# A change to a kernel

A Trainium2 kernel in Tile. Each change is traced through the code before it is run; then its result is given, and at the end why.

## The inputs

From the reference program:

~~~python
D_MODEL = 2048
BATCH = 1
SEQ = 512
DEPTH = 1
CHUNK = 64
Q_BLOCK = 128
SB_HEADS = 8
SB_HEAD_DIM = 128
D_SB = SB_HEADS * SB_HEAD_DIM
D_CONV = D_MODEL // 2
CONV_WIDTH = 31
D_FF = 4 * D_MODEL
EPS = 1e-6
IN_SPLITS = (D_SB, D_SB, D_SB, D_CONV, D_CONV, D_MODEL, D_MODEL)
D_IN = sum(IN_SPLITS)
kernel_name = "stickbreak_conformer_gated_hybrid"
_drawn_inputs = setup_inputs
def setup_inputs(seed: int = 0) -> dict:
    key = jax.random.key(seed)
    ks = jax.random.split(key, 17)
    L = DEPTH
    nrm = lambda k, shape, fan_in: jax.random.normal(k, shape, jnp.float32) * (fan_in ** -0.5)
    gain = lambda k, shape: 1.0 + 0.02 * jax.random.normal(k, shape, jnp.float32)
    small = lambda k, shape: 0.02 * jax.random.normal(k, shape, jnp.float32)
    return {
        "x": jax.random.normal(ks[0], (BATCH, SEQ, D_MODEL), jnp.float32),
        "g_pre_mix": gain(ks[1], (L, D_MODEL)),
        "w_in": nrm(ks[2], (L, D_MODEL, D_IN), D_MODEL),
        "b_in": small(ks[3], (L, D_IN)),
        "w_dw": nrm(ks[4], (L, CONV_WIDTH, D_CONV), CONV_WIDTH),
        "b_dw": small(ks[5], (L, D_CONV)),
        "g_conv_ln": gain(ks[6], (L, D_CONV)),
        "b_conv_ln": small(ks[7], (L, D_CONV)),
        "w_sb_out": nrm(ks[8], (L, D_SB, D_MODEL), D_SB),
        "w_conv_out": nrm(ks[9], (L, D_CONV, D_MODEL), D_CONV),
        "w_o": nrm(ks[10], (L, D_MODEL, D_MODEL), D_MODEL),
        "g_post_mix": gain(ks[11], (L, D_MODEL)),
        "g_pre_mlp": gain(ks[12], (L, D_MODEL)),
        "w_up": nrm(ks[13], (L, D_MODEL, D_FF), D_MODEL),
        "w_down": nrm(ks[14], (L, D_FF, D_MODEL), D_FF),
        "g_post_mlp": gain(ks[15], (L, D_MODEL)),
    }
def setup_inputs(seed=0):
    import zlib
    import numpy as np
    out = dict(_drawn_inputs(seed))
    spreads = {}
    factors = {'g_pre_mix': 2.985,
     'g_conv_ln': 15.006,
     'b_conv_ln': 15.854,
     'g_post_mix': 10.698,
     'g_pre_mlp': 42.163,
     'g_post_mlp': 55.548,
     'b_in': 4.075,
     'b_dw': 5.563}
    for name, (base, spread) in spreads.items():
        noise = np.random.default_rng([zlib.crc32(name.encode()), seed]).standard_normal(out[name].shape)
        drawn = base * np.exp(spread * noise) if base else spread * noise
        out[name] = __import__('jax').numpy.asarray(drawn.astype(out[name].dtype))
    for name, factor in factors.items():
        out[name] = (out[name] * factor).astype(out[name].dtype)
    return out
~~~

## The kernel

This version passes the check below. Lines that stand in the diff are not repeated here, as marked.

~~~python
import math
from contextlib import ExitStack
import concourse.bass as bass
import concourse.tile as tile
from concourse import mybir
from concourse._compat import with_exitstack
F32 = mybir.dt.float32
F32R = mybir.dt.float32r
AF = mybir.ActivationFunctionType
ALU = mybir.AluOpType
P = 128
D = 2048
T = 512
KT = D // P
H = 8
DC = 1024
CW = 31
DFF = 8192
EPS = 1e-6
HALF = 8
AHEAD = 1000
WARM = 8
NF = DFF // P
_COLS = {}
_n = 0
for _name, _w in (
    ("g_pre", 16), ("b_q", 8), ("b_k", 8), ("b_a", 8), ("b_b", 8), ("b_gs", 16), ("b_gc", 16),
    ("w_dw", 8 * CW), ("b_dw", 8), ("g_ln", 8), ("b_ln", 8), ("g_post", 16), ("g_pre2", 16),
):
    _COLS[_name] = _n
    _n += _w
NCOL = _n
@with_exitstack
def block_kernel(ctx: ExitStack, tc: tile.TileContext, xT, w_qkgg, w_v, b_v, par, w_sb, w_cv, w_o, w_up, w_dn, g_post2, out):
    nc = tc.nc
# ... lines 36 to 47 stand in the diff
        return rpool.tile([P, T], dt, tag="e", bufs=4, name=name)
    def pg(name):
        return psg.tile([P, T], F32, tag="pg", name=name)
    def pa(name):
        return psa.tile([P, T], F32, tag="pa", name=name)
    def f32(ap):
        return ap.bitcast(F32)
    def split(hi, lo, src):
        S.activation(hi, src, AF.Copy)
        V.tensor_tensor(out=lo, in0=src, in1=f32(hi), op=ALU.subtract)
    def load_w(src, name):
        with tc.high_priority(offset=AHEAD):
            raw = wpool.tile([P, HALF * P], F32, tag="raw", name=f"raw_{name}")
            nc.sync.dma_start(raw, src)
            hi = wpool.tile([P, HALF * P], F32R, tag="whi", name=f"whi_{name}")
            lo = wpool.tile([P, HALF * P], F32R, tag="wlo", name=f"wlo_{name}")
            split(hi, lo, raw)
        return hi, lo
    def mm3(ps, wh, wl, xh, xl, start, stop):
        PE.matmul(ps, lhsT=wh, rhs=xh, start=start, stop=False)
        PE.matmul(ps, lhsT=wh, rhs=xl, start=False, stop=False)
        PE.matmul(ps, lhsT=wl, rhs=xh, start=False, stop=stop)
    def strip(name, halves, X, bank=pg):
        ps = bank(f"ps_{name}")
        n = len(halves) * HALF
        for i, src in enumerate(halves):
            wh, wl = load_w(src, f"{name}_{i}")
            for k in range(HALF):
                kt = i * HALF + k
                cs = slice(k * P, (k + 1) * P)
                mm3(ps, wh[:, cs], wl[:, cs], X[kt][0], X[kt][1], kt == 0, kt == n - 1)
        return ps
    def strip_in(i, X):
        return strip(f"in{i}", [w_qkgg[i, 0], w_qkgg[i, 1]], X)
    par_sb = cpool.tile([P, NCOL], F32, name="par_sb")
    nc.scalar.dma_start(par_sb[:, :KT], par[:, :KT])
    nc.scalar.dma_start(par_sb[:, KT:], par[:, KT:])
    def col(name, i=0):
        c = _COLS[name] + i
        return par_sb[:, c:c + 1]
    cst = cpool.tile([P, P], F32, name="cst")
    V.memset(cst, 1.0)
    ones = cpool.tile([P, P], F32R, name="ones")
    V.tensor_copy(ones, cst)
    zero = rpool.tile([P, P], F32, tag="dg", bufs=3, name="zero")
    V.memset(zero, 0.0)
    never = cpool.tile([P, P], F32R, name="never")
    G.affine_select(out=never, in_=zero, compare_op=ALU.is_gt, fill=-1e30, base=0, pattern=[[1, P]], channel_multiplier=-1)
    tri = cpool.tile([P, P], F32R, name="tri")
    G.affine_select(out=tri, in_=cst, compare_op=ALU.is_gt, fill=0.0, base=0, pattern=[[-1, P]], channel_multiplier=1)
    ident = cpool.tile([P, P], F32, name="ident")
    G.affine_select(out=ident, in_=cst, compare_op=ALU.is_equal, fill=0.0, base=0, pattern=[[1, P]], channel_multiplier=-1)
    eye = cpool.tile([P, P], F32R, name="eye")
    G.affine_select(out=eye, in_=cst, compare_op=ALU.is_equal, fill=0.0, base=0, pattern=[[1, P]], channel_multiplier=-1)
    epsc = cpool.tile([P, 1], F32, name="epsc")
    V.memset(epsc, EPS)
    def rsqrt4(name, ps, n):
        w = ps.shape[-1]
        v = cpool.tile([P, w], F32, tag="rsv", bufs=2, name=f"{name}_v")
        r = cpool.tile([P, w], F32, name=f"{name}_r")
        q = cpool.tile([P, w], F32, tag="rsq", bufs=2, name=f"{name}_q")
        last = S.activation(q, ps, AF.Sqrt, scale=1.0 / n, bias=epsc)
        V.tensor_scalar(out=v, in0=ps, scalar1=1.0 / n, scalar2=EPS, op0=ALU.mult, op1=ALU.add)
        V.reciprocal(out=r, in_=q)
        V.tensor_tensor(out=q, in0=r, in1=r, op=ALU.mult)
        V.scalar_tensor_tensor(out=q, in0=q, scalar=-0.5, in1=v, op0=ALU.mult, op1=ALU.mult)
        V.scalar_tensor_tensor(out=r, in0=q, scalar=1.5, in1=r, op0=ALU.add, op1=ALU.mult)
        return r, last
    def spread(dst, c4, name):
        w = c4.shape[-1]
        ps = pa(f"{name}_sp")
        for t in range(w):
            dg = rpool.tile([P, P], F32, tag="dg", bufs=3, name=f"{name}_dg{t}")
            V.tensor_scalar(out=dg, in0=ident, scalar1=c4[:, t:t + 1], scalar2=None, op0=ALU.mult)
            PE.matmul(ps[:, t * P:(t + 1) * P], lhsT=cst, rhs=dg, start=True, stop=True)
        S.activation(dst, ps[:, :w * P], AF.Copy)
    def tokcol(srcs, name):
        w = srcs[0].shape[-1] // P
        ps = pa(f"{name}_tc")
        for t in range(w):
            for i, src in enumerate(srcs):
                PE.matmul(ps[:, 2 * t:2 * t + 2], lhsT=src[:, t * P:(t + 1) * P], rhs=cst[:, 0:2], start=(i == 0), stop=(i == len(srcs) - 1))
        return ps[:, 0:2 * w:2]
    def rms(dst, srcs, name):
        c4, last = rsqrt4(name, tokcol(srcs, name), D)
        spread(dst, c4, name)
        return c4, last
    def accum_sq(ssum, src, i, name):
        if i == 0:
            S.activation(ssum, src, AF.Square)
        else:
            sq = et(f"{name}_sq{i}")
            S.activation(sq, src, AF.Square)
            V.tensor_tensor(out=ssum, in0=ssum, in1=sq, op=ALU.add)
    S.preload_act_table_set("sqrt_and_others")
    wrm = rpool.tile([P, T], F32R, tag="r", name="wrm")
    V.tensor_scalar(out=wrm, in0=cst[:, 0:1].to_broadcast([P, T]), scalar1=0.0, scalar2=None, op0=ALU.mult)
    wps = pa("wps")
    for i in range(WARM):
        PE.matmul(wps, lhsT=wrm[:, 0:P], rhs=wrm, start=True, stop=True)
    X = []
    ssx = cpool.tile([P, T], F32, tag="stat", bufs=4, name="ssx")
# ... lines 150 to 156 stand in the diff
        X.append((xh, xl))
    def load_wv(g, j):
        raw = wpool.tile([P, 2 * T], F32, tag="raw", name=f"raw_v{g}_{j}")
        hi = wpool.tile([P, 2 * T], F32R, tag="whi", name=f"whi_v{g}_{j}")
        lo = wpool.tile([P, 2 * T], F32R, tag="wlo", name=f"wlo_v{g}_{j}")
        parts = (slice(0, T), slice(T, 2 * T)) if g == 0 and j == 0 else (slice(0, 2 * T),)
        for i, cs in enumerate(parts):
            nc.sync.dma_start(raw[:, cs], w_v[g, j][:, cs])
            split(hi[:, cs], lo[:, cs], raw[:, cs])
            if g == 0:
                load_x(2 * j + i)
        if g == 0 and len(parts) == 1:
            load_x(2 * j + 1)
        return hi, lo
    rstdq = cpool.tile([P, T], F32, tag="stat", bufs=4, name="rstdq")
    rstd1 = cpool.tile([P, T], F32, tag="stat", bufs=4, name="rstd1")
    def v_mm(pss, g, j, wh, wl):
        for kk in range(2):
            kt = 2 * j + kk
            ws = slice(kk * T, (kk + 1) * T)
            for t in range(4):
                ts_ = slice(t * P, (t + 1) * P)
                mm3(pss[t], X[kt][0][:, ts_], X[kt][1][:, ts_], wh[:, ws], wl[:, ws], kt == 0, kt == KT - 1)
    def v_out(pss, g):
        vs = []
        bv = rt(f"bv{g}")
        nc.scalar.dma_start(bv, b_v[g * T:(g + 1) * T].partition_broadcast(P))
# ... lines 184 to 190 stand in the diff
    pss0 = [pg(f"psv0_{t}") for t in range(4)]
    for j in range(KT // 2):
        wh, wl = load_wv(0, j)
        v_mm(pss0, 0, j, wh, wl)
    with tc.high_priority(offset=AHEAD):
        rcol, last = rms(rstd1, [ssx], "rms1")
    pss1 = [pa(f"psv1_{t}") for t in range(4)]
    for j in range(KT // 2):
        with tc.high_priority(offset=AHEAD):
            wh, wl = load_wv(1, j)
        v_mm(pss1, 1, j, wh, wl)
    with tc.issue_after(last.ins):
        S.preload_act_table_set("natural_log_exp_and_others")
    inv = 1.0 / math.sqrt(P)
    O = []
    V.tensor_scalar(out=rstdq, in0=rstd1, scalar1=inv, scalar2=None, op0=ALU.mult)
    bq = cpool.tile([P, H], F32, name="bq")
    V.tensor_scalar(out=bq, in0=par_sb[:, _COLS["b_q"]:_COLS["b_q"] + H], scalar1=inv, scalar2=None, op0=ALU.mult)
    def qk(i, bias, scale, name):
# ... lines 210 to 216 stand in the diff
    BLK = {0: (0, 0), 1: (1, 0), 2: (2, 0), 3: (1, 384)}
    WID = (512, 512, 256)
    def attention(h, q, k, vs):
        hd = slice((h % 4) * P, (h % 4 + 1) * P)
        zp = [pa(f"z{h}_{b}") for b in range(3)]
        for kb in range(4):
            b, c0 = BLK[kb]
            n = T - kb * P
            ks = slice(kb * P, (kb + 1) * P)
            mm3(zp[b][:, c0:c0 + n], k[0][:, ks], k[1][:, ks], q[0][:, kb * P:], q[1][:, kb * P:], True, False)
            PE.matmul(zp[b][:, c0:c0 + P], lhsT=eye, rhs=never, start=False, stop=True)
        z, sh, sl = [], [], []
        for b in range(3):
            w = WID[b]
            zt, lt = rt(f"zt{h}_{b}"), rt(f"lt{h}_{b}")
            S.activation(lt[:, :w], zp[b][:, :w], AF.Abs)
            S.activation(lt[:, :w], lt[:, :w], AF.Exp, scale=-1.0)
            S.activation(lt[:, :w], lt[:, :w], AF.Ln, bias=1.0)
            spt = rt(f"sp{h}_{b}")
            V.scalar_tensor_tensor(out=spt[:, :w], in0=zp[b][:, :w], scalar=0.0, in1=lt[:, :w], op0=ALU.max, op1=ALU.add)
            hi, lo = rt(f"sh{h}_{b}", F32R), rt(f"sl{h}_{b}", F32R)
            split(hi[:, :w], lo[:, :w], spt[:, :w])
            V.scalar_tensor_tensor(out=zt[:, :w], in0=zp[b][:, :w], scalar=0.0, in1=lt[:, :w], op0=ALU.min, op1=ALU.subtract)
            z.append(zt)
            sh.append(hi)
            sl.append(lo)
        ah, al = [], []
        sf = [pa(f"sf{h}_{b}") for b in range(3)]
        for b in range(3):
            w = WID[b]
            for kb in range(4):
                if BLK[kb][0] != b:
                    continue
                c0 = BLK[kb][1]
                n = T - kb * P
                todo = [(tri, kb, c0, n)]
                for k2 in range(kb + 1, 4):
                    todo.append((ones, k2, c0 + (k2 - kb) * P, T - k2 * P))
                todo = [(m, src, o, nn) for m, k2, o, nn in todo for src in ((sh, k2), (sl, k2))]
                for i, (m, (src, k2), o, nn) in enumerate(todo):
                    b2, c2 = BLK[k2]
                    PE.matmul(sf[b][:, o:o + nn], lhsT=m, rhs=src[b2][:, c2:c2 + nn], start=(i == 0), stop=(i == len(todo) - 1))
            V.tensor_tensor(out=z[b][:, :w], in0=z[b][:, :w], in1=sf[b][:, :w], op=ALU.subtract)
            e_ = S.activation(z[b][:, :w], z[b][:, :w], AF.Exp)
            hi, lo = rt(f"ah{h}_{b}", F32R), rt(f"al{h}_{b}", F32R)
            split(hi[:, :w], lo[:, :w], z[b][:, :w])
            ah.append(hi)
            al.append(lo)
        po = pa(f"po{h}")
        for kb in range(4):
# ... lines 267 to 273 stand in the diff
    vs0 = v_out(pss0, 0)
    vs1 = v_out(pss1, 1)
    for h in range(H):
        vs = vs0 if h < 4 else vs1
        q = qk(h, bq[:, h:h + 1], rstdq, f"q{h}")
        k = qk(8 + h, col("b_k", h), rstd1, f"k{h}")
        with tc.high_priority(offset=2 * AHEAD):
            last_exp = attention(h, q, k, vs)
    def gated(ps, bias, name):
        t = et(f"gt_{name}")
        V.tensor_tensor(out=t, in0=ps, in1=rstd1, op=ALU.mult)
        gated.last = S.activation(t, t, AF.Sigmoid, bias=bias)
        return t
    s1 = cpool.tile([P, T], F32, tag="stat", bufs=4, name="s1")
    s2 = cpool.tile([P, T], F32, tag="stat", bufs=4, name="s2")
    ACC = []
    bg = []
    def conv(c, u, acc):
        V.tensor_scalar(out=acc, in0=u, scalar1=col("w_dw", c * CW + CW - 1), scalar2=col("b_dw", c), op0=ALU.mult, op1=ALU.add)
        for j in range(CW - 1):
            sft = CW - 1 - j
            V.scalar_tensor_tensor(out=acc[:, sft:], in0=u[:, :T - sft], scalar=col("w_dw", c * CW + j), in1=acc[:, sft:], op0=ALU.mult, op1=ALU.add)
            yield
        if c == 0:
            V.tensor_copy(s1, acc)
        else:
            V.tensor_tensor(out=s1, in0=s1, in1=acc, op=ALU.add)
        yield
    def glu(c):
        psx = strip_in(16 + c, X)
        u = rt(f"u{c}")
        V.tensor_tensor(out=u, in0=psx, in1=rstd1, op=ALU.mult)
        psb = strip_in(24 + c, X)
        if c < 2:
            with tc.issue_after(last_exp.ins):
                sg = gated(psb, col("b_b", c), f"glu{c}")
        else:
            sg = gated(psb, col("b_b", c), f"glu{c}")
        V.scalar_tensor_tensor(out=u, in0=u, scalar=col("b_a", c), in1=sg, op0=ALU.add, op1=ALU.mult)
        acc = rt(f"acc{c}")
        ACC.append(acc)
        bg.append(conv(c, u, acc))
    def drain(n):
        while n > 0 and bg:
            try:
                next(bg[0])
                n -= 1
            except StopIteration:
                bg.pop(0)
    for c in range(8):
        glu(c)
        drain(14)
    SW = []
    def swish():
        mu = cpool.tile([P, T], F32, tag="stat", bufs=4, name="mu")
        mu4 = cpool.tile([P, 4], F32, name="mu4")
        V.tensor_scalar(out=mu4, in0=tokcol([s1], "lnm"), scalar1=1.0 / DC, scalar2=None, op0=ALU.mult)
        spread(mu, mu4, "lnm")
        yield
        for c in range(8):
            V.tensor_tensor(out=ACC[c], in0=ACC[c], in1=mu, op=ALU.subtract)
            accum_sq(s2, ACC[c], c, "lnv")
            yield
            yield
        rl4, _ = rsqrt4("lnr", tokcol([s2], "lnv"), DC)
        spread(mu, rl4, "lnr")
        yield
        for c in range(8):
            V.tensor_tensor(out=ACC[c], in0=ACC[c], in1=mu, op=ALU.mult)
            sg = rt(f"lsg{c}")
            S.activation(sg, ACC[c], AF.Sigmoid, scale=col("g_ln", c), bias=col("b_ln", c))
            S.activation(ACC[c], ACC[c], AF.Identity, scale=col("g_ln", c), bias=col("b_ln", c))
            yield
            V.tensor_tensor(out=sg, in0=sg, in1=ACC[c], op=ALU.mult)
            SW.append(sg)
            yield
    bg.append(swish())
    M = []
    for e in range(KT):
# ... lines 353 to 366 stand in the diff
    sgs = {}
    for e in range(KT + LEAD):
        if e < KT:
            ps = strip_in(48 + e, X)
            sgs[e] = gated(ps, col("b_gc", e), f"gc{e}")
            if e == KT - 1:
                with tc.issue_after(gated.last.ins):
                    S.preload_act_table_set("sqrt_and_others")
        if e < LEAD:
            continue
        e -= LEAD
        sg = sgs.pop(e)
        po = strip(f"cv{e}", [w_cv[e]], U)
        V.tensor_tensor(out=sg, in0=po, in1=sg, op=ALU.mult)
# ... lines 381 to 387 stand in the diff
        w = []
        for i, src in enumerate(halves):
# ... lines 390 to 396 stand in the diff
    ssy = cpool.tile([P, T], F32, tag="stat", bufs=4, name="ssy")
    Y = []
    WUP = {}
    for e in range(KT):
        if e in (6, 8):
# ... lines 402 to 408 stand in the diff
            sql = et("ssy_sql")
            S.activation(sql, ps, AF.Square)
        S.activation(y, ps, AF.Copy)
        Y.append(y)
    rstdy = cpool.tile([P, T], F32, tag="stat", bufs=4, name="rstdy")
    rms(rstdy, [ssy, sql], "rmsy")
    ss1 = cpool.tile([P, T], F32, tag="stat", bufs=4, name="ss1")
    X1, HG = [], []
    for e in range(KT):
# ... lines 418 to 424 stand in the diff
                V.scalar_tensor_tensor(out=Y[i], in0=Y[i], scalar=col("g_post", i), in1=rstdy, op0=ALU.mult, op1=ALU.mult)
            if 0 <= i - 1 < KT:
                e = i - 1
                V.tensor_tensor(out=X1[e], in0=X1[e], in1=Y[e], op=ALU.add)
                S.activation(HG[e][0], X1[e], AF.Identity, scale=col("g_pre2", e))
            if 0 <= i - 3 < KT:
                e = i - 3
                V.scalar_tensor_tensor(out=HG[e][1], in0=X1[e], scalar=col("g_pre2", e), in1=f32(HG[e][0]), op0=ALU.mult, op1=ALU.subtract)
    FIRST = 3
    psu = [pg(f"ps_up{f}") for f in range(FIRST)]
    f = FIRST - 1
    WUP[f] = []
    for i in range(2):
        wh, wl = load_w(w_up[f, i], f"up{f}_{i}")
        WUP[f] += [(wh, wl, slice(k * P, (k + 1) * P)) for k in range(HALF)]
    for kt in range(KT):
        for f in range(FIRST):
            wh, wl, cs = WUP[f][kt]
            mm3(psu[f], wh[:, cs], wl[:, cs], HG[kt][0], HG[kt][1], kt == 0, kt == KT - 1)
    for e in range(KT):
        accum_sq(ss1, X1[e], e, "ss1")
    rstd2 = cpool.tile([P, T], F32, tag="stat", bufs=4, name="rstd2")
    with tc.high_priority(offset=AHEAD):
        rms(rstd2, [ss1], "rms2")
    HT = T // 2
    dpool = ctx.enter_context(tc.tile_pool(name="dpool", bufs=1, space=bass.MemoryType.DRAM))
    x1T = [dpool.tile([P, D], F32, name=f"x1T{t}") for t in range(4)]
    dF = [dpool.tile([P, 7 * HT], F32, name=f"dF{i}") for i in range(NF // 2)]
    for t in range(4):
        for g in range(4):
            ps = pa(f"xt{t}_{g}")
            for j in range(4):
                PE.transpose(ps[:, j * P:(j + 1) * P], X1[4 * g + j][:, t * P:(t + 1) * P], ident)
            xt = et(f"xt{t}_{g}")
# ... lines 459 to 480 stand in the diff
        up_pair(i)
    KC = 8
    NK = NF // (2 * KC)
    NE = D // (2 * T)
    FORM = {}
    def forms(c, step):
        c0, w = {1: (0, 2 * HT), 2: (3 * HT, 2 * HT), 3: (5 * HT, 2 * HT), 4: (2 * HT, HT)}[step]
        names = {1: ("s3", "s4"), 2: ("s2", "a11"), 3: ("a12", "a22"), 4: ("s1",)}[step]
        for k in range(KC):
# ... lines 490 to 500 stand in the diff
    def wraw(c, e, i, j, m, tag):
# ... lines 502 to 524 stand in the diff
        else:
            V.tensor_tensor(out=dst, in0=dst, in1=src, op=sign)
    spare = [cpool.tile([P, T], F32, tag="stat", bufs=4, name=f"acc_s{i}") for i in range(2)]
    def acc(name, i):
        return spare.pop() if i >= 18 else rt(name)
    ACC = {}
    ssp = cpool.tile([P, 16], F32, name="ssp")
    g2 = []
    xt = {}
    def square(t, n, src):
        junk = et(f"junk{t}_{n}")
        S.activation(junk, src, AF.Square, accum_out=ssp[:, 4 * t + n:4 * t + n + 1])
    def gain(src, n):
        G.tensor_tensor(out=src, in0=src, in1=g2[n], op=ALU.mult)
    with tc.high_priority(offset=AHEAD):
        for step in range(1, 5):
            forms(0, step)
    for c in range(NK):
        last = c == NK - 1
        for e in range(NE):
            if c == 0:
                for n, name in enumerate(("c", "u", "x", "y", "z")):
# ... lines 547 to 581 stand in the diff
                    add(A["u"][t], pu[t])
# ... lines 583 to 603 stand in the diff
                    add(A["c"][t], pb[t], first=c == 0)
                    add(A["y"][t], py[t], first=c == 0)
                    if last:
                        square(t, 2 * e, A["c"][t])
# ... lines 608 to 626 stand in the diff
                    add(A["x"][t], px[t], first=c == 0)
                    if last:
                        square(t, 2 * e + 1, A["x"][t])
                        add(A["z"][t], px[t])
                        square(2 + t, 2 * e + 1, A["z"][t])
# ... lines 632 to 650 stand in the diff
    import numpy as np
    import concourse.bacc as bacc
    from concourse.bass_utils import run_bass_kernel_spmd
    c_ = np.ascontiguousarray
    def cols(v):
        return np.asarray(v).reshape(-1, P).T
    def strips(w):
        w = np.asarray(w)
        k, e = w.shape
        return c_(w.reshape(k // (HALF * P), HALF, P, e // P, P).transpose(3, 0, 2, 1, 4)).reshape(e // P, k // (HALF * P), P, HALF * P)
    win = np.asarray(w_in)[0]
    bin_ = np.asarray(b_in)[0]
    par = {
        "g_pre": cols(g_pre_mix), "b_q": cols(bin_[0:1024]), "b_k": cols(bin_[1024:2048]),
        "b_a": cols(bin_[3072:4096]), "b_b": cols(bin_[4096:5120]), "b_gs": cols(bin_[5120:7168]), "b_gc": cols(bin_[7168:9216]),
        "w_dw": np.asarray(w_dw)[0].reshape(CW, 8, P).transpose(2, 1, 0).reshape(P, 8 * CW), "b_dw": cols(b_dw),
        "g_ln": cols(g_conv_ln), "b_ln": cols(b_conv_ln), "g_post": cols(g_post_mix), "g_pre2": cols(g_pre_mlp),
    }
    wv = win[:, 2048:3072].reshape(8, 2, P, 2, T).transpose(3, 0, 2, 1, 4)
    arrays = {
        "xT": c_(np.asarray(x)[0].T).reshape(KT, P, T),
        "w_qkgg": strips(np.concatenate([win[:, 0:2048], win[:, 3072:]], axis=1)),
        "w_v": c_(wv).reshape(2, 8, P, 2 * T),
        "b_v": c_(bin_[2048:3072]),
        "par": c_(np.concatenate([par[n] for n in _COLS], axis=1)),
        "w_sb": strips(np.asarray(w_sb_out)[0])[:, 0],
        "w_cv": strips(np.asarray(w_conv_out)[0])[:, 0],
        "w_o": strips(np.asarray(w_o)[0]),
        "w_up": strips(np.asarray(w_up)[0]),
        "w_dn": c_(np.asarray(w_down)[0].reshape(NF // 16, 4, 2, 2, P, 2, 2, T).transpose(0, 5, 3, 6, 1, 4, 2, 7)).reshape(NF // 16, 2, 2, 2, 4, P, 2 * T),
        "g_post2": c_(np.asarray(g_post_mlp).reshape(-1)),
    }
    nc = bacc.Bacc("TRN2", target_bir_lowering=False, num_devices=1, dynamic_dma_scratch_size=1024)
    aps = {n: nc.dram_tensor(n, a.shape, mybir.dt.from_np(a.dtype), kind="ExternalInput").ap() for n, a in arrays.items()}
    out = nc.dram_tensor("out", (T, D), F32, kind="ExternalOutput").ap()
    with tile.TileContext(nc, schedule_with_timeline_sim=True) as tc:
        block_kernel(tc, out=out, **aps)
    r = run_bass_kernel_spmd(nc, [arrays], core_ids=[0])
    return np.asarray(r.results[0]["out"]).reshape(1, T, D)
~~~

## The check

Each version is built for the chip and then run in the instruction-level simulator with its race detector on. The run must end, and the outputs must be finite and agree with the reference within bounds. A version can fail by a data race, a semaphore race, a deadlock, NaN or inf, wrong values, a read of memory that it has not written, or a refusal by the build. The simulator fills memory that was never written with NaN and refuses most reads of bytes that still belong to an earlier tile. Tile gives a tile its slot at its first write; tiles of one tag take their slots in the order in which the code first writes them, while other ready work may be reordered; a deadlock over slots is found when the kernel is built.

## Change 1, to the kernel above

~~~diff
--- before.py
+++ after.py
@@ -36,12 +36,15 @@
     V, S, G, PE = nc.vector, nc.scalar, nc.gpsimd, nc.tensor
     cpool = ctx.enter_context(tc.tile_pool(name="cpool", bufs=1))
     wpool = ctx.enter_context(tc.tile_pool(name="wpool", bufs=3))
-    spool = ctx.enter_context(tc.tile_pool(name="spool", bufs=64))
+    spool = ctx.enter_context(tc.tile_pool(name="spool", bufs=32))
     rpool = ctx.enter_context(tc.tile_pool(name="rpool", bufs=18))
     psg = ctx.enter_context(tc.tile_pool(name="psg", bufs=4, space=bass.MemoryType.PSUM))
     psa = ctx.enter_context(tc.tile_pool(name="psa", bufs=4, space=bass.MemoryType.PSUM))
-    def st(name, dt=F32R):
-        return spool.tile([P, T], dt, tag="s", name=name)
+    def wide(name, dt=F32R):
+        return spool.tile([P, 2 * T], dt, tag="s", name=name)
+    def st2(name, dt=F32R):
+        t = wide(name, dt)
+        return t[:, :T], t[:, T:]
     def rt(name, dt=F32):
         return rpool.tile([P, T], dt, tag="r", name=name)
     def et(name, dt=F32):
@@ -150,7 +153,7 @@
     def load_x(kt):
         xr = rt(f"xr{kt}")
         nc.sync.dma_start(xr, xT[kt])
-        xh, xl = st(f"xh{kt}"), st(f"xl{kt}")
+        xh, xl = st2(f"x{kt}")
         S.activation(xh, xr, AF.Identity, scale=col("g_pre", kt))
         V.scalar_tensor_tensor(out=xl, in0=xr, scalar=col("g_pre", kt), in1=f32(xh), op0=ALU.mult, op1=ALU.subtract)
         accum_sq(ssx, xr, kt, "ssx")
@@ -184,7 +187,7 @@
         for t in range(4):
             tmp = et(f"vt{g}_{t}")
             V.scalar_tensor_tensor(out=tmp, in0=pss[t], scalar=rcol[:, t:t + 1], in1=bv, op0=ALU.mult, op1=ALU.add)
-            vh, vl = st(f"vh{g}_{t}"), st(f"vl{g}_{t}")
+            vh, vl = st2(f"v{g}_{t}")
             split(vh, vl, tmp)
             vs.append((vh, vl))
         return vs
@@ -210,7 +213,7 @@
         ps = strip_in(i, X)
         t = et(f"t_{name}")
         V.tensor_tensor(out=t, in0=ps, in1=scale, op=ALU.mult)
-        hi, lo = st(f"{name}h"), st(f"{name}l")
+        hi, lo = st2(name)
         S.activation(hi, t, AF.Identity, bias=bias)
         V.scalar_tensor_tensor(out=lo, in0=t, scalar=bias, in1=f32(hi), op0=ALU.add, op1=ALU.subtract)
         return hi, lo
@@ -267,7 +270,7 @@
             b, c0 = BLK[kb]
             n = T - kb * P
             mm3(po[:, kb * P:], vs[kb][0][:, hd], vs[kb][1][:, hd], ah[b][:, c0:c0 + n], al[b][:, c0:c0 + n], kb == 0, kb == 3)
-        oh, ol = st(f"oh{h}"), st(f"ol{h}")
+        oh, ol = st2(f"o{h}")
         split(oh, ol, po)
         O.append((oh, ol))
         return e_
@@ -353,14 +356,16 @@
         ps = strip_in(32 + e, X)
         sg = gated(ps, col("b_gs", e), f"gs{e}")
         po = strip(f"sb{e}", [w_sb[e]], O)
-        m = st(f"m{e}", F32)
+        if e % 2 == 0:
+            mm = st2(f"m{e}", F32)
+        m = mm[e % 2]
         V.tensor_tensor(out=m, in0=po, in1=sg, op=ALU.mult)
         M.append(m)
         drain(14)
     drain(1000)
     U = []
     for c in range(8):
-        uh, ul = st(f"uh{c}"), st(f"ul{c}")
+        uh, ul = st2(f"u{c}")
         split(uh, ul, SW[c])
         U.append((uh, ul))
     LEAD = 3
@@ -381,7 +386,7 @@
         V.tensor_tensor(out=M[e], in0=M[e], in1=sg, op=ALU.add)
     MG = []
     for e in range(KT):
-        mh, ml = st(f"mh{e}"), st(f"ml{e}")
+        mh, ml = st2(f"mg{e}")
         split(mh, ml, M[e])
         MG.append((mh, ml))
     def load_s(halves, name):
@@ -390,7 +395,7 @@
             raw = wpool.tile([P, HALF * P], F32, tag="raw", name=f"raw_{name}_{i}")
             nc.sync.dma_start(raw, src)
             for j in range(2):
-                hi, lo = st(f"whi_{name}_{i}{j}"), st(f"wlo_{name}_{i}{j}")
+                hi, lo = st2(f"w_{name}_{i}{j}")
                 split(hi, lo, raw[:, j * T:(j + 1) * T])
                 w += [(hi, lo, slice(k * P, (k + 1) * P)) for k in range(4)]
         return w
@@ -402,7 +407,9 @@
             f = (e - 6) // 2
             WUP[f] = load_s([w_up[f, 0], w_up[f, 1]], f"up{f}")
         ps = strip(f"o{e}", [w_o[e, 0], w_o[e, 1]], MG)
-        y = st(f"y{e}", F32)
+        if e % 2 == 0:
+            yy = st2(f"y{e}", F32)
+        y = yy[e % 2]
         if e < KT - 1:
             accum_sq(ssy, ps, e, "ssy")
         else:
@@ -418,7 +425,7 @@
         x1 = rt(f"x1_{e}")
         nc.sync.dma_start(x1, xT[e])
         X1.append(x1)
-        HG.append((st(f"hh{e}"), st(f"hl{e}")))
+        HG.append(st2(f"h{e}"))
     with tc.manual_schedule(engines={mybir.EngineType.DVE}):
         for i in range(KT + 3):
             if i < KT:
@@ -459,22 +466,21 @@
             S.activation(xt, ps, AF.Copy)
             nc.sync.dma_start(x1T[t][:, g * T:(g + 1) * T], xt)
     def up_pair(i):
-        F = []
-        for f in (2 * i, 2 * i + 1):
+        FF = wide(f"f{i}", F32)
+        F = [FF[:, :T], FF[:, T:]]
+        for n, f in enumerate((2 * i, 2 * i + 1)):
             ps = psu[f] if f < FIRST else strip(f"up{f}", [w_up[f, 0], w_up[f, 1]], HG, pa if f == 4 else pg)
             r = et(f"fr{f}")
             V.scalar_tensor_tensor(out=r, in0=ps, scalar=0.0, in1=rstd2, op0=ALU.max, op1=ALU.mult)
-            ft = st(f"f{f}", F32)
-            S.activation(ft, r, AF.Square)
-            F.append(ft)
+            S.activation(F[n], r, AF.Square)
         a11, a21, a12, a22 = F[0][:, :HT], F[0][:, HT:], F[1][:, :HT], F[1][:, HT:]
-        sa, sb = st(f"sa{i}", F32), st(f"sb{i}", F32)
-        V.tensor_tensor(out=sa[:, :HT], in0=a21, in1=a22, op=ALU.add)
-        V.tensor_tensor(out=sb[:, :HT], in0=a11, in1=a21, op=ALU.subtract)
-        V.tensor_tensor(out=sa[:, HT:], in0=sa[:, :HT], in1=a11, op=ALU.subtract)
-        V.tensor_tensor(out=sb[:, HT:], in0=a12, in1=sa[:, HT:], op=ALU.subtract)
-        nc.sync.dma_start(dF[i][:, 0:2 * HT], sb)
-        nc.sync.dma_start(dF[i][:, 2 * HT:4 * HT], sa)
+        sw = wide(f"sw{i}", F32)
+        s3, s4, s1_, s2_ = [sw[:, n * HT:(n + 1) * HT] for n in range(4)]
+        V.tensor_tensor(out=s1_, in0=a22, in1=a21, op=ALU.subtract)
+        V.tensor_tensor(out=s3, in0=a11, in1=a21, op=ALU.subtract)
+        V.scalar_tensor_tensor(out=s2_, in0=s1_, scalar=-1.0, in1=a11, op0=ALU.mult, op1=ALU.subtract)
+        V.scalar_tensor_tensor(out=s4, in0=a12, scalar=-1.0, in1=s2_, op0=ALU.mult, op1=ALU.subtract)
+        nc.sync.dma_start(dF[i][:, 0:4 * HT], sw)
         nc.sync.dma_start(dF[i][:, 4 * HT:5 * HT], a11)
         nc.sync.dma_start(dF[i][:, 5 * HT:7 * HT], F[1])
     for i in range(NF // 2):
@@ -490,11 +496,12 @@
             raw = et(f"fraw{c}_{step}_{k}")
             nc.sync.dma_start(raw[:, :w], dF[c * KC + k][:, c0:c0 + w])
             if step < 4:
-                hi, lo = st(f"fh{c}_{step}_{k}"), st(f"fl{c}_{step}_{k}")
+                hi, lo = st2(f"f{c}_{step}_{k}")
                 split(hi, lo, raw)
             else:
-                both = st(f"fb{c}_{step}_{k}")
-                hi, lo = both[:, :HT], both[:, HT:]
+                if k % 2 == 0:
+                    both = wide(f"fb{c}_{k}")
+                hi, lo = [both[:, (2 * (k % 2) + n) * HT:(2 * (k % 2) + n + 1) * HT] for n in range(2)]
                 split(hi, lo, raw[:, :HT])
             for n, name in enumerate(names):
                 FORM[name, k] = (hi[:, n * HT:(n + 1) * HT], lo[:, n * HT:(n + 1) * HT])
@@ -502,23 +509,22 @@
         raw = wpool.tile([P, 2 * T], F32, tag="raw", name=f"raw_{tag}{c}_{e}_{m}")
         nc.sync.dma_start(raw, w_dn[c, e, i, j, m])
         return raw
-    def wsplit(srcs, name):
+    def grow(t, c, e, i, j, m):
+        nc.gpsimd.dma_start(t, w_dn[c, e, i, j, m], accum_op=ALU.add)
+    def wsplit(src, name):
         hi = wpool.tile([P, 2 * T], F32R, tag="whi", name=f"whi_{name}")
         lo = wpool.tile([P, 2 * T], F32R, tag="wlo", name=f"wlo_{name}")
-        w = 2 * T // len(srcs)
-        for n, src in enumerate(srcs):
-            split(hi[:, n * w:(n + 1) * w], lo[:, n * w:(n + 1) * w], src)
+        split(hi, lo, src)
         return hi, lo
-    def products(m, work, first):
+    def product(m, banks, name, w, start):
         for k2 in range(2):
             k = 2 * m + k2
             ws = slice(k2 * T, (k2 + 1) * T)
-            for (banks, name, (wh, wl)), start in zip(work, first):
-                ah, al = FORM[name, k]
-                for t in range(2):
-                    ts_ = slice(t * P, (t + 1) * P)
-                    for n, (a, b) in enumerate(((ah, wh), (ah, wl), (al, wh))):
-                        PE.matmul(banks[t], lhsT=a[:, ts_], rhs=b[:, ws], start=start and k == 0 and n == 0, stop=k == KC - 1 and n == 2, skip_group_check=True)
+            (ah, al), (wh, wl) = FORM[name, k], w
+            for t in range(2):
+                ts_ = slice(t * P, (t + 1) * P)
+                for n, (a, b) in enumerate(((ah, wh), (ah, wl), (al, wh))):
+                    PE.matmul(banks[t], lhsT=a[:, ts_], rhs=b[:, ws], start=start and k == 0 and n == 0, stop=k == KC - 1 and n == 2, skip_group_check=True)
     def add(dst, src, sign=ALU.add, first=False):
         if first:
             S.activation(dst, src, AF.Copy)
@@ -547,35 +553,44 @@
                     for t in range(2):
                         ACC[name, e, t] = acc(f"acc_{name}{e}{t}", 10 * e + 2 * n + t)
             A = {name: [ACC[name, e, t] for t in range(2)] for name in "cuxyz"}
-            px, py = [pg(f"px{c}_{e}_{t}") for t in range(2)], [pg(f"py{c}_{e}_{t}") for t in range(2)]
-            T3 = {}
-            for m in range(4):
+            one, two = (pg, pa) if e % 2 == 0 else (pa, pg)
+            px, py = [one(f"px{c}_{e}_{t}") for t in range(2)], [one(f"py{c}_{e}_{t}") for t in range(2)]
+            pb, pu = [two(f"pb{c}_{e}_{t}") for t in range(2)], [two(f"pu{c}_{e}_{t}") for t in range(2)]
+            more = e == NE - 1 and not last
+            tag = f"{c}_{e}"
+            TW = []
+            def run(banks, name, src, start, ahead=AHEAD):
+                for m in range(4):
+                    with tc.high_priority(offset=ahead):
+                        w = wsplit(src(m), f"{name}_{tag}_{m}")
+                    product(m, banks, name, w, start)
+            def base(m):
                 with tc.high_priority(offset=AHEAD):
-                    b22, b12 = wraw(c, e, 1, 1, m, "b22_"), wraw(c, e, 0, 1, m, "b12_")
-                    for k2 in range(2):
-                        cs = slice(k2 * T, (k2 + 1) * T)
-                        T3[2 * m + k2] = st(f"t3_{c}_{e}_{m}_{k2}", F32)
-                        V.tensor_tensor(out=T3[2 * m + k2], in0=b22[:, cs], in1=b12[:, cs], op=ALU.subtract)
-                    w22 = wsplit([b22], f"b22_{c}_{e}_{m}")
-                    w3 = wsplit([T3[2 * m], T3[2 * m + 1]], f"t3_{c}_{e}_{m}")
-                products(m, ((px, "s4", w22), (py, "s3", w3)), (True, True))
+                    TW.append(wide(f"tw{tag}_{m}", F32))
+                    nc.sync.dma_start(TW[m], w_dn[c, e, 1, 1, m])
+                return TW[m]
+            def grown(i, j):
+                def src(m):
+                    grow(TW[m], c, e, i, j, m)
+                    return TW[m]
+                return src
+            def plain(i, j):
+                return lambda m: wraw(c, e, i, j, m, f"b{i}{j}_")
+            def last_sum(m):
+                raw = wraw(c, e, 0, 1, m, "t1_")
+                grow(raw, c, e, 0, 0, m)
+                return raw
+            run(px, "s4", base, True)
+            run(py, "s3", grown(0, 1), True)
             with tc.high_priority(offset=2 * AHEAD):
                 for t in range(2):
                     add(A["z"][t], py[t], first=c == 0)
                     add(A["z"][t], px[t], ALU.subtract)
-            if e == NE - 1 and not last:
+            if more:
                 with tc.high_priority(offset=AHEAD):
                     forms(c + 1, 1)
-            pb, pu = [pa(f"pb{c}_{e}_{t}") for t in range(2)], [pa(f"pu{c}_{e}_{t}") for t in range(2)]
-            for m in range(4):
-                with tc.high_priority(offset=AHEAD):
-                    b11 = wraw(c, e, 0, 0, m, "b11_")
-                    w11 = wsplit([b11], f"b11_{c}_{e}_{m}")
-                    for k2 in range(2):
-                        t3 = T3[2 * m + k2]
-                        V.tensor_tensor(out=t3, in0=t3, in1=b11[:, k2 * T:(k2 + 1) * T], op=ALU.add)
-                    w2 = wsplit([T3[2 * m], T3[2 * m + 1]], f"t2_{c}_{e}_{m}")
-                products(m, ((pb, "a11", w11), (pu, "s2", w2)), (True, True))
+            run(pb, "a11", plain(0, 0), True)
+            run(pu, "s2", grown(0, 0), True)
             with tc.high_priority(offset=2 * AHEAD):
                 for t in range(2):
                     add(A["u"][t], pb[t], first=c == 0)
@@ -583,21 +598,16 @@
                     if last:
                         for name, by in (("x", "u"), ("y", "u"), ("z", "x")):
                             V.tensor_tensor(out=A[name][t], in0=A[name][t], in1=A[by][t], op=ALU.add)
-            if e == NE - 1 and not last:
+            if more:
                 with tc.high_priority(offset=AHEAD):
                     forms(c + 1, 2)
-            for m in range(4):
-                with tc.high_priority(offset=AHEAD):
-                    b21 = wraw(c, e, 1, 0, m, "b21_")
-                    w21 = wsplit([b21], f"b21_{c}_{e}_{m}")
-                    for k2 in range(2):
-                        cs = slice(k2 * T, (k2 + 1) * T)
-                        V.tensor_tensor(out=b21[:, cs], in0=b21[:, cs], in1=T3[2 * m + k2], op=ALU.subtract)
-                    w4 = wsplit([b21], f"t4_{c}_{e}_{m}")
-                products(m, ((pb, "a12", w21), (py, "a22", w4)), (False, False))
+            run(pb, "a12", plain(1, 0), False)
+            run(py, "a22", grown(1, 0), False)
             if last and not g2:
                 for n in range(4):
-                    g2.append(st(f"g2_{n}", F32))
+                    if n % 2 == 0:
+                        gg = st2(f"g2_{n}", F32)
+                    g2.append(gg[n % 2])
                     nc.sync.dma_start(g2[n], g_post2[n * T:(n + 1) * T].partition_broadcast(P))
             with tc.high_priority(offset=2 * AHEAD):
                 for t in range(2):
@@ -608,19 +618,16 @@
                         square(2 + t, 2 * e, A["y"][t])
                         gain(A["c"][t], 2 * e)
                         gain(A["y"][t], 2 * e)
-            if e == NE - 1 and not last:
+            if more:
                 with tc.high_priority(offset=AHEAD):
                     forms(c + 1, 3)
-            for m in range(4):
-                with tc.high_priority(offset=AHEAD):
-                    b12, b11 = wraw(c, e, 0, 1, m, "c12_"), wraw(c, e, 0, 0, m, "c11_")
-                    V.tensor_tensor(out=b12, in0=b12, in1=b11, op=ALU.subtract)
-                    w1 = wsplit([b12], f"t1_{c}_{e}_{m}")
-                products(m, ((px, "s1", w1),), (False,))
+            run(px, "s1", last_sum, False)
             if last and e == NE - 1:
                 for t in range(4):
                     for n in range(4):
-                        xt[t, n] = st(f"x1t{t}_{n}", F32)
+                        if n % 2 == 0:
+                            xx = st2(f"x1t{t}_{n}", F32)
+                        xt[t, n] = xx[n % 2]
                         nc.sync.dma_start(xt[t, n], x1T[t][:, n * T:(n + 1) * T])
             with tc.high_priority(offset=2 * AHEAD):
                 for t in range(2):
@@ -632,19 +639,21 @@
                         if e < NE - 1:
                             gain(A["x"][t], 2 * e + 1)
                             gain(A["z"][t], 2 * e + 1)
-            if e == NE - 1 and not last:
+            if more:
                 with tc.high_priority(offset=AHEAD):
                     forms(c + 1, 4)
     for t in (0, 2, 1, 3):
         ss = cpool.tile([P, 1], F32, name=f"ss3_{t}")
         V.tensor_reduce(out=ss, in_=ssp[:, 4 * t:4 * t + 4], op=ALU.add, axis=mybir.AxisListType.X)
         r, _ = rsqrt4(f"rms3{t}", ss, D)
+        rn = cpool.tile([P, 1], F32, name=f"rn3_{t}")
+        V.tensor_scalar(out=rn, in0=r, scalar1=-1.0, scalar2=None, op0=ALU.mult)
         for n in range(4):
             a = ACC[("cx" if t < 2 else "yz")[n % 2], n // 2, t % 2]
             if n < 3:
-                V.scalar_tensor_tensor(out=a, in0=a, scalar=r, in1=xt[t, n], op0=ALU.mult, op1=ALU.add)
+                V.scalar_tensor_tensor(out=a, in0=a, scalar=(r, rn)[n % 2], in1=xt[t, n], op0=ALU.mult, op1=ALU.add)
             else:
-                V.scalar_tensor_tensor(out=a, in0=a, scalar=r, in1=g2[n], op0=ALU.mult, op1=ALU.mult)
+                V.scalar_tensor_tensor(out=a, in0=a, scalar=rn, in1=g2[n], op0=ALU.mult, op1=ALU.mult)
                 V.tensor_tensor(out=a, in0=a, in1=xt[t, n], op=ALU.add)
             nc.sync.dma_start(out[t * P:(t + 1) * P, n * T:(n + 1) * T], a)
 def kernel(x, g_pre_mix, w_in, b_in, w_dw, b_dw, g_conv_ln, b_conv_ln, w_sb_out, w_conv_out, w_o, g_post_mix, g_pre_mlp, w_up, w_down, g_post_mlp):
~~~

### Trace

1. The hunks.
- Pool: `spool` goes from 64 slots of [P,T] to 32 slots of [P,2T]; `st2` returns the two halves of one `wide` tile.
- `load_x`, `v_out`, `qk`, `attention`, `U`, `MG`, `load_s`, `HG`: each hi/lo pair shares one tile.
- `m`, `y`, `g2`, `xt`, `both`: two neighbours share one tile.
- `up_pair`: `FF` and `sw` are wide; s1, s2 and s4 get new signs; one DMA writes `dF[i][:, 0:4*HT]`.
- `grow`: a GpSimd DMA with `accum_op=ALU.add`; `wsplit` takes one source; `product` takes one form.
- Down loop: `px, py` and `pb, pu` swap between `pg` and `pa` on odd `e`; `TW` replaces `T3`; seven `run` calls.
- Epilogue: `rn = -r` scales odd `n`.

2. Space: 64 × 2048 B and 32 × 4096 B are both 131072 B per partition. `rn` adds four [P,1] tiles.

3. Layout of `dF`. `sw` holds s3, s4, s1, s2 at 0, HT, 2HT, 3HT; a11 lies at 4HT, `F[1]` at 5HT. `forms` reads step 1 from 0 as ("s3","s4"), step 2 from 3HT as ("s2","a11"), step 3 from 5HT, step 4 from 2HT. All four match. In step 4, k=0 takes columns 0:256 and 256:512 of `both`, k=1 takes 512:768 and 768:1024, which ends at the tile's edge.

4. The forms, against the old ones marked with a prime.
- s1' = a21+a22, s2' = s1'−a11, s3' = a11−a21, s4' = a12−s2'.
- New s1 = a22−a21; s3 = a11−a21.
- `s2_` = −s1−a11 = a21−a22−a11.
- `s4` = −a12−s2 = a11−a12−a21+a22.

The weight side can now only add, so the signs need a full expansion.

5. Weights per run, in program order.
- px: s4·B22; later += s1·(B12+B11).
- py: s3·(B22+B12); later += a22·(B22+B12+B11+B21).
- pb: a11·B11; later += a12·B21.
- pu: s2·(B22+B12+B11).

`grown(1, 0)` adds B21 onto TW, which already holds three blocks.

6. Does each accumulator reach its block? The line `add(A["u"][t], pu[t])` is unchanged, so u = a11·B11 + s2·(B22+B12+B11). On the last chunk x += u, y += u, z += x.
- c = a11·B11 + a12·B21 = C11.
- y = u + py. B11: a11 + (a21−a22−a11) + a22 = a21. B12 and B22: s2 + s3 + a22 = (a21−a22−a11) + (a11−a21) + a22 = 0. B21: a22. So y = C21, and `r` is right for even `n`.
- x = u + px. B11: a11 + s2 + s1 = 0. B12: s2 + s1 = −a11. B22: s2 + s4 = −a12. So x = −C12.
- z = s3(B22+B12) − s4·B22 + u + px. The last `add(A["z"][t], px[t])` cancels s4·B22 of the last chunk; earlier chunks cancel through z += x. B11: 0. B12: s3 + s2 + s1 = −a21. B22: s3 + s2 = −a22. So z = −C22.

Odd `n` selects x or z, and those take `rn`; n=3 multiplies by `rn` and `g2[3]`, then adds `xt`. The squares ignore sign. On c=0 with `first`, u and z are copied before the later adds. The algebra closes.

7. Is the accumulating DMA legal and ordered? The Trainium skill, "DMA: Bandwidth & Descriptors", gives accumulation to GpSimd-issued DMAs only, and warns that an accumulate beside another access of the same bytes loses a write. Source and destination are both F32, so nothing casts. `TW[m]` is written by `nc.sync.dma_start`, read by `split`, then written by `grow`; all are accesses to one tile, for which Tile places the waits. In `last_sum`, the SP load of `raw` and the GpSimd accumulate share a tile likewise. The destination names each element once. One doubt stays: `dynamic_dma_scratch_size=1024` sizes the descriptor ring, and no printed line of the passing code issues a GpSimd DMA. The same page counts 9 read and 9 write descriptors of 16 B per engine for a 128-partition transfer, 4608 B over 16 engines, spread on 32 partitions. How the builder checks that size, the Trainium skill does not say.

8. PSUM slots. e=0: px, py fill `pg` (4), pb, pu fill `pa` (4). e=1: px, py take `pa` slots in write order: px0, px1 need the old pb pair, freed after the "c" add; py needs the old pu pair, freed after the "u" add. pb then takes old `pg` slots; py of e=0 is freed at the "y" add, px at the final adds. All readers precede in program order and depend on no e=1 work. Each tile opens with `start` at k=0, n=0; second groups add with `start=False` on set bits. Cycle-free.

9. Tag "s" slots, attention, h=7: X 16 + vs1 4 + O 7 + q, k 2 + o7 1 = 30. At h=3: 16 + 8 + 3 + 3 = 30. Within 32.

10. The M loop: X 16 + O 8 + M 8 = 32 at e=14; the old count was 32+16+16 = 64 of 64. U needs 8 once O is released after `sb15`, with X 16 + M 8 live: 32 again, and O's last readers precede U. MG follows the release of X and U: M 8 + MG 16.

11. The Y loop: M dies as MG is written. MG 16 + WUP 8 + Y 8 = 32 at e=14. It fits exactly, and `y14` waits only on tiles already dead. Then MG is freed: Y 8 + WUP 8 + HG 16 = 32. A Y pair frees later than a single did, but HG needs no Y slot. `up_pair(0)` needs 2 slots after WUP and Y die.

12. Down phase. FORM holds 8+8+8+4 = 28, TW 4: 32. At e=0 of c=1, TW needs four slots. Forms of c+1 step 1 take the 8 slots of s4/s3, dead after the second run; step 2 those of s2/a11; step 3 those of a12/a22, with old TW dead after that run's split; step 4 writes 4 after the s1 run. Live at the next `base`: 28 plus 4 new. The TW of e=1 waits on the TW of e=0, whose last split is earlier. Tight, with no cycle.

13. Last chunk. `g2` (2 tiles) is written at e=0 after `run(py, "a22", ...)`: 28 + 2 with TW dead = 30. At e=1 `base` needs 4 TW while 28 + 2 are live: 34 against 32. Does it deadlock? TW0 and TW1 take the two free slots. TW2 needs a release. TW0 lives until the a22 run of e=1, after `run(px, "s4", ...)` m=2 in PE order. The s3/s4 tiles share a slot and live until `run(py, "s3", ...)`. Its m=0 needs only TW0, but its `wsplit` writes "whi", a tag written in code order after the `wsplit` of TW2 in the s4 run. That write needs TW2. `g2` is first written before TW of e=1 under tag "s" and lives to the epilogue. Every other FORM tile is read later in e=1, through "whi" tiles written later still. No slot frees.

14. Check against the old count: FORM 16·3 + 8 = 56, T3 8, `g2` 4: 68 against 64, which also exceeds. There the s4 and s3 products ran in one `m` loop, so m=0 needed 2 T3 tiles and released forms k=0,1 (4 tiles); T3 for m=0,1 fit the 4 free slots, and m=2 took released ones. The new split into two runs removes that early release. `if last and not g2` fires at e=0, as printed.

15. Weighing. The algebra, layout and PSUM slots close. The slot cycle on tag "s" at c=NK−1, e=1, TW2 follows from printed lines and write order on every schedule, and the build finds it. A refusal over the GpSimd descriptor scratch is possible but unsupported by the code. The forecast is a deadlock at build.

Verdict before the run: it deadlocks (chance of passing: 7 in 100).

### Result

The version deadlocked.

~~~text
DeadlockException: Deadlock detected!
Tile raw_b00_3_1_3_17676 (needed by I-17677, InstDMACopy from kernel.py::510) is waiting for a slot of tag 'raw' of pool 'wpool' (bufs=3); all of that tag's slots are held by raw_b00_3_1_0_17622, raw_b00_3_1_1_17640, raw_b00_3_1_2_17658.
Tile tw3_1_3_17532 (needed by I-17533, InstDMACopy from kernel.py::570) is waiting for a slot of tag 's' of pool 'spool' (bufs=32); all of that tag's slots are held by f3_1_0_16394, f3_1_1_16399, f3_1_2_16404, f3_1_3_16409, f3_1_4_16414, f3_1_5_16419, f3_1_6_16424, f3_1_7_16429, f3_2_0_16578, f3_2_1_16583, f3_2_2_16588, f3_2_3_16593, f3_2_4_16598, f3_2_5_16603, f3_2_6_16608, f3_2_7_16613, f3_3_0_16762, f3_3_1_16767, f3_3_2_16772, f3_3_3_16777, f3_3_4_16782, f3_3_5_16787, f3_3_6_16792, f3_3_7_16797, fb3_0_16880, fb3_2_16889, fb3_4_16898, fb3_6_16907, g2_2_17359, tw3_1_0_17478, tw3_1_1_17496, tw [cut]
If the tiles on a line above must be live at the same time, raise bufs= for their tag or give some of them another tag.
  line 695, in kernel: with tile.TileContext(nc, schedule_with_timeline_sim=True) as tc:
~~~

## Trying a fix

Step 13 found this cycle, one tile early: `g2_0` is already released, so 28 form tiles, `g2_2` and three `tw3_1` tiles fill 32 slots and `tw3_1_3` waits. The list is cut. `g2_2` first serves at `e=1`, so loading it there frees the needed slot.

~~~diff
--- before.py
+++ after.py
@@ -604,6 +604,6 @@
             run(pb, "a12", plain(1, 0), False)
             run(py, "a22", grown(1, 0), False)
-            if last and not g2:
-                for n in range(4):
+            if last:
+                for n in range(2 * e, 2 * e + 2):
                     if n % 2 == 0:
                         gg = st2(f"g2_{n}", F32)
~~~

At `e=1` 28 form tiles and four `TW` tiles make exactly 32; `g2_0` frees its slot after the `e=0` gains, which need no `e=1` work. `g2_2` then follows the a22 run, when form and `TW` slots are free, before `gain` reads `g2[2]`. Bytes stay the same. The remaining risk is a fault never reached before, chiefly in the GpSimd accumulating DMAs with the small descriptor scratch. Chance of passing: 82 in 100.

The patched version passed the check.

The run confirms that taking each `g2` pair at its own `e` closes the slot cycle, and that nothing behind it fails the check; the patched version was not run on a chip. The patch cures the fault. It gives up only the early load of `g2_2`, and keeps `TW`, `grow` and the seven runs. That pair could also be loaded at `e=1` right after the s3 run.

## Why change 1 failed

The deciding rule is Tile's, given with the check: tiles of one tag are first written in code order. Every tile that holds a slot has its last reader behind a "whi" tile that comes after the "whi" of s4, m=3, so none can be released. The "raw" line is a consequence of the same wait.

The kernel before the change loaded `g2` at the same place, with 56 + 2 + 8 = 66 tiles against 64 slots. There s4 and s3 shared one `m` loop, so m=0 released four form tiles before m=3 needed slots.

On a chip. The build stops while the instructions are being ordered, so no program exists and nothing reaches a chip.

The trace in hindsight. Step 13 decided it, with the right cause and a count off by one.

- Step 13: "34 against 32" is 33, and "the two free slots" are three. `g2` "lives to the epilogue" holds only for `g2_2`; `g2_0` dies at the e=0 `gain` calls. "TW2 needs a release" should name TW3, as should the two later mentions of TW2 in that step.
- Step 14: "`g2` 4: 68" is 2, giving 66. "the 4 free slots" are 6, so T3 for m=0 to m=2 fit them and only m=3 took released ones.
- Step 15: "TW2" is `tw3_1_3`.

Step 8: `px0` and `px1` of `e=1` do not need the old `pb` pair, because the `pu` pair of the same tag is freed earlier, at the "u" add, and any free slot of the tag serves; its finding of no cycle stands. The patched version keeps `grow` and the new signs, so the build accepts the scratch size doubted in step 7 and the algebra holds in simulation.

To carry over. When a change splits a loop that read two operands of one tile into separate runs, recount the tag's live tiles at the last write of the first run, since that tile now frees only in the second. Give each early-loaded tile its own last reader in that count.
